# A change to a kernel

A Trainium2 kernel in raw Bass. Each change is traced through the code before it is run; then its result is given, and at the end why.

## The inputs

From the reference program:

~~~python
D_MODEL = 1024
BATCH = 1
SEQ = 256
DEPTH = 1
HEAD_DIM = 64
D_MIX = D_MODEL
MOBA_HEADS = (D_MIX // 2) // HEAD_DIM
NSA_HEADS = (D_MIX // 2) // HEAD_DIM
NSA_KV_GROUPS = 2
MOBA_BLOCK = 256
MOBA_TOPK = 3
MOBA_QCHUNK = 32
NSA_CMP_LEN = 32
NSA_CMP_STRIDE = 16
NSA_CMP_HIDDEN = 256
NSA_SLC_BLOCK = 64
NSA_SLC_TOPN = 16
NSA_WINDOW = 512
NSA_QCHUNK = 64
NSA_N_GATES = 3
REL_BUCKETS = 32
REL_MAX_EXACT = REL_BUCKETS // 2
REL_MAX_DIST = 128
N_BIAS_HEADS = MOBA_HEADS + NSA_HEADS
D_FF = 2816
RMS_EPS = 1e-6
PROJ_SIZES = (MOBA_HEADS * HEAD_DIM,) * 3 + (NSA_HEADS * HEAD_DIM,) + (NSA_KV_GROUPS * HEAD_DIM,) * 6 + (NSA_HEADS * NSA_N_GATES,)
D_IN_PROJ = sum(PROJ_SIZES)
PROJ_SPLITS = tuple(int(s) for s in np.cumsum(PROJ_SIZES)[:-1])
DEPTH_2 = 2
CHUNK = 64
N_MEM = 256
MIX_WIDTH = (D_MODEL * 3) // 4
N_MIX_HEADS = MIX_WIDTH // HEAD_DIM
MEM_WIDTH = D_MODEL - MIX_WIDTH
N_MEM_HEADS = MEM_WIDTH // HEAD_DIM
DECAY_LORA = 64
AAA_LORA = 64
GATE_LORA = 128
def setup_inputs(seed=0):
    out = dict(first_inputs(seed))
    for name, value in second_inputs(seed + 1).items():
        if name != "x":
            out[name + "_2"] = value
    return out
def setup_inputs(seed=0):
    import zlib
    import numpy as np
    out = dict(_drawn_inputs(seed))
    spreads = {}
    factors = {'norm_mix': 2.929,
     'cmp_pos_k': 4.331,
     'norm_ffn2': 2.804,
     'rwkv_w_up_2': 8.0,
     'rwkv_k_k_2': 4.895,
     'rwkv_k_a_2': 2.915,
     'rwkv_lnx_g_2': 8.0,
     'rwkv_lnx_b_2': 8.0}
    for name, (base, spread) in spreads.items():
        noise = np.random.default_rng([zlib.crc32(name.encode()), seed]).standard_normal(out[name].shape)
        drawn = base * np.exp(spread * noise) if base else spread * noise
        out[name] = __import__('jax').numpy.asarray(drawn.astype(out[name].dtype))
    for name, factor in factors.items():
        out[name] = (out[name] * factor).astype(out[name].dtype)
    return out
~~~

## The kernel

This version passes the check below. Parts that the changes do not touch are left out, as marked.

~~~python
import math
from contextlib import ExitStack
import numpy as np
import concourse.bass as bass
from concourse import mybir
F32 = mybir.dt.float32
F32R = mybir.dt.float32r
ALU = mybir.AluOpType
ACT = mybir.ActivationFunctionType
AX = mybir.AxisListType
NT = 256
DM = 1024
NF = 22
NRAW = 4
NHL = 3
UW = 2048
BIG = 1e30
ALPHA = 4.0 ** 0.25
DECAY = math.exp(-0.5)
C_ID, C_TRI, C_KEEP, C_NEG, C_BLK, C_BLK2 = 0, 128, 256, 384, 512, 640
C_MLT, C_MLE, C_LEV, C_SCAN, C_I64, C_ONES, C_FLIP = 642, 706, 770, 1154, 1410, 1474, 1602
C_END = C_FLIP
C_SEL = C_FLIP + 128
C_ALL = C_SEL + 72 + 768
# ... lines 25 to 31 stand in the diff
class Queue:
    def __init__(self, engine, sem):
        self.engine, self.sem, self.n, self.seen, self.last = engine, sem, 0, {}, None
    def wait(self, *toks):
        for t in toks:
            if t is None:
                continue
            if isinstance(t, list):
                self.wait(*t)
                continue
            sem, value = t
            if self.seen.get(id(sem), 0) < value:
                self.seen[id(sem)] = value
                self.engine.wait_ge(sem, value)
    def __call__(self, fn, *toks):
        self.wait(*toks)
# ... lines 48 to 50 left out
    def quiet(self, fn):
        self.last = fn(self.engine)
    def mark(self):
        self.n += 1
        self.last.then_inc(self.sem, 1)
        return (self.sem, self.n)
def program(nc, ctx, ws, cst, vec, base, relx, gains, x_in, mem_in, lora, gup, lnx, w2, out, stop=None, dump=None):
    def sb(name, shape, dt=F32):
# ... lines 59 to 70 left out
    cs = sb("cs", [128, C_END])
    vc = sb("vc", [128, V_END])
    sm = sb("sm", [128, 256])
    AR = sb("AR", [128, 20992])
    P = [ctx.enter_context(nc.psum_tensor(f"P{i}", [128, 512], F32)) for i in range(8)]
    T = Queue(nc.tensor, sem("s_T"))
    V = Queue(nc.vector, sem("s_V"))
    S = Queue(nc.scalar, sem("s_S"))
    G = Queue(nc.gpsimd, sem("s_G"))
    Y = Queue(nc.sync, sem("s_Y"))
    counts, sent = {}, {}
    def dma(q, o, i, s, *toks):
        q.wait(*toks)
        counts[id(s)] = counts.get(id(s), 0) + 16
        q.quiet(lambda e: e.dma_start(o, i).then_inc(s, 16))
# ... lines 86 to 98 left out
    t_load, t_hi, t_lo, t_done = {}, {}, {}, {}
    st = {"dma": 0, "hi": 0, "split": 0, "take": 0}
# ... lines 101 to 113 left out
    def split_hi(v):
        while st["hi"] <= v and st["hi"] < nu:
            u = st["hi"]
            st["hi"] += 1
            if not kinds[u]:
                continue
            i = int(sidx[u])
            slot = i % NHL
            free = t_done[split_units[i - NHL]] if i >= NHL else None
            pump()
            r, h = raw[u % NRAW], whi[slot]
            t_hi[u] = S(lambda e: e.activation(h[:, :], r[:, :], ACT.Copy), t_load[u], free)
    def split(v):
        while st["split"] <= v and st["split"] < nu:
# ... lines 128 to 134 left out
            free = t_done[split_units[i - NHL]] if i >= NHL else None
# ... lines 136 to 139 left out
    def reach(ahead):
        v = st["take"]
        for j in range(v + 1, min(v + ahead + 1, nu)):
            if kinds[j]:
                i = int(sidx[j])
                if i >= NHL and split_units[i - NHL] not in t_done:
                    break
            v = j
        return v
    def take(ahead=2):
        u = st["take"]
        split(u)
        split(reach(ahead))
        st["take"] += 1
        pump()
        if not kinds[u]:
            return u, raw[u % NRAW], None, t_load[u]
        slot = int(sidx[u]) % NHL
        return u, whi[slot], wlo[slot], t_lo[u]
    def done(u, tok):
        t_done[u] = tok
        pump()
    pf = [[] for _ in range(8)]
    ring = {"i": 0, "over": list(range(8))}
    def bank():
        ring["i"] += 1
        b = ring["over"][ring["i"] % len(ring["over"])]
        T.wait(*pf[b])
        pf[b] = []
        return b
    def mm(o, l, r, start=True, stop=True):
        T.quiet(lambda e: e.matmul(o, l, r, start=start, stop=stop, skip_group_check=True))
# ... lines 172 to 175 left out
    def tr(o, i, n=128, base=0):
        T.quiet(lambda e: e.transpose(o, i, cs[base:base + n, C_ID + base:C_ID + base + n]))
# ... lines 178 to 192 left out
    XN = AR[:, 0:2048].rearrange("p (a n) -> p a n", a=2)
    SL = AR[:, 2048:2560].rearrange("p (a n) -> p a n", a=2)
    HF = AR[:, 2560:3072].rearrange("p (a n) -> p a n", a=2)
# ... lines 196 to 209 left out
    def norm_step(t_acc, scale, t_gain):
        t0, tm, t1, t3, toks = {}, {}, {}, {}, []
# ... lines 212 to 224 left out
        for a in range(2):
# ... lines 226 to 233 left out
            t4 = V(lambda e: e.reciprocal(sm[:, 10 + a:11 + a], sm[:, 6 + a:7 + a]), t3)
# ... lines 235 to 243 left out
    xt = {"free": None}
    def turn(src, toks, banks=(4, 5, 6, 7), ks=range(8), by_quarter=True):
        ready, banks, n, last = [[], []], list(banks), 0, []
        ks = list(ks)
        for a in range(2):
            for g in range(0, len(ks), 4):
                kk = ks[g:g + 4]
                need = toks[a][g // 4] if by_quarter else toks[a]
                b = banks[n % len(banks)]
                n += 1
                T.wait(*pf[b], need, k_cst)
                for j, k in enumerate(kk):
                    tr(P[b][:, j * 128:(j + 1) * 128], src(a, k))
                t0 = T.mark()
                last.append(t0)
                w = len(kk) * 128
                pv = P[b][:, 0:w].rearrange("p (k n) -> p k n", k=len(kk))
                oh = xth[:, kk[0]:kk[0] + len(kk), a * 128:(a + 1) * 128]
                ol = xtl[:, kk[0]:kk[0] + len(kk), a * 128:(a + 1) * 128]
                t1 = S(lambda e, pv=pv, oh=oh: e.activation(oh, pv, ACT.Copy), t0, xt["free"])
                t2 = V(lambda e, pv=pv, oh=oh, ol=ol: e.tensor_tensor(ol, pv, oh.bitcast(F32), ALU.subtract), t1, xt["free"])
                pf[b] = [t1, t2]
                ready[g // 4] += [t1, t2]
        return ready, last
    def tiles(t):
        return lambda a, k: t[:, a, k * 128:(k + 1) * 128]
    arena = {"free": []}
    def ffn(t_xt, filler=None):
        lo, sl_free, hf_free, hh_free = {}, {}, {}, {}
        first = {"v": True}
        def gate_up(f):
            u, wh, wl, tw = take()
            b = 4 + f % 3
            T.wait(tw, t_xt[0], *pf[b])
            for s in range(2):
                for k in range(8):
                    if k == 4:
                        T.wait(t_xt[1])
# ... lines 282 to 288 left out
            t2 = V(lambda e: e.tensor_tensor(HF[:, i, :], P[b][:, NT:2 * NT], SL[:, i, :], ALU.mult), t1, hf_free.get(f - 2))
            sl_free[f] = t2
            pf[b] = [t1, t2]
            t3 = S(lambda e: e.activation(hh[:, j, :], HF[:, i, :], ACT.Copy), t2, hh_free.get(f - 3))
            t4 = V(lambda e: e.tensor_tensor(hl[:, j, :], HF[:, i, :], hh[:, j, :].bitcast(F32), ALU.subtract), t3)
# ... lines 294 to 296 left out
        def down(j):
            u, wh, wl, tw = take(2 if j < NF // 2 - 1 else 1)
            T.wait(tw)
            last = j == NF // 2 - 1
            ta = []
# ... lines 302 to 316 left out
        for j in range(NF // 2):
# ... lines 318 to 325 left out
            if filler is not None:
                filler(j)
        arena["free"] = []
        return t
    def residual(t_acc, scale):
        toks = []
        for a in range(2):
            r = []
            for h in range(2):
                xs = x[:, a, h * 512:(h + 1) * 512]
                t = V(lambda e, xs=xs, b=2 * a + h: e.scalar_tensor_tensor(out=xs, in0=P[b][:, :], scalar=scale, in1=xs,
                                                                          op0=ALU.mult, op1=ALU.add), t_acc[a], t_alpha["v"])
# ... lines 338 to 342 left out
    def scale_x(scale, *toks):
        t_alpha["v"] = [G(lambda e, a=a: e.tensor_scalar(x[:, a, :], x[:, a, :], ALPHA / scale, None, ALU.mult), *toks)
                        for a in range(2)]
    def proj_cols(n_units, evac):
        for n in range(n_units):
            u, wh, wl, tw = take()
            b = bank()
            T.wait(tw)
            for s in range(2):
                for k in range(8):
                    c = (s * 8 + k) * 128
                    mm3(P[b][:, s * NT:(s + 1) * NT], wh[:, c:c + 128], wl[:, c:c + 128],
                        xth[:, k, :], xtl[:, k, :], k == 0, k == 7)
            t = T.mark()
            done(u, t)
# ... lines 358 to 364 stand in the diff
            u, wh, wl, tw = take()
            T.wait(tw)
            for k in range(per):
                kk = n * per + k
                for a in range(2):
                    mm3(P[bb[a]][:, 0:width], xth[:, kk, a * 128:(a + 1) * 128], xtl[:, kk, a * 128:(a + 1) * 128],
# ... lines 371 to 396 stand in the diff
        sb_, pb_ = {}, {}
        nL = len(L)
        def wd(u):
            return [(0, 128), (128, 256)] if u["bias"] is not None else [(0, 256), (256, 256)]
        def s0(i):
            u = units[i]
            b = rs[i % len(rs)]
            T.wait(*pf[b], u["need"])
            for a in range(2):
                o, w = wd(u)[a]
                mm(P[b][:, o:o + w], u["q"][:, a * 128:(a + 1) * 128], u["k"][:, 0:w])
            tS[i] = T.mark()
            sb_[i] = b
        def s1(i):
            u, b, r = units[i], sb_[i], i % nL
            ex, tm = [], []
            for a in range(2):
                o, w = wd(u)[a]
                m = mx[:, 4 * (i % 4) + a:4 * (i % 4) + a + 1]
                if u["bias"] is not None:
                    bi = u["bias"][:, 128:256] if a == 0 else u["bias"]
                    tm.append(V(lambda e, o=o, w=w, m=m, bi=bi: e.tensor_tensor_reduce(
                        L[r][:, o:o + w], P[b][:, o:o + w], bi, 1.0, -3e38, ALU.add, ALU.max, m), tS[i], tE.get(i - nL)))
                else:
                    tm.append(V(lambda e, o=o, w=w, m=m: e.tensor_reduce(m, P[b][:, o:o + w], AX.X, ALU.max), tS[i],
# ... lines 422 to 424 left out
            for a in range(2):
                o, w = wd(u)[a]
                src = L[r] if u["bias"] is not None else P[b]
                ex.append(S(lambda e, a=a, o=o, w=w, src=src: e.activation(
                    Pr[r][:, o:o + w], src[:, o:o + w], ACT.Exp, bias=nm[:, a:a + 1], scale=1.0,
# ... lines 430 to 447 left out
        def s3(i):
# ... lines 449 to 451 left out
            if i == 0:
                T.wait(*pf[OB[0]], *pf[OB[1]])
# ... lines 454 to 472 left out
    def run(steps, n=None):
        if n is None:
            for _ in steps:
                pass
        else:
            for _ in range(n):
                next(steps, None)
# ... lines 480 to 482 left out
    CB = AR[:, 20352:20592].rearrange("p (h a n) -> p h a n", h=8, a=2)
# ... lines 484 to 492 left out
    t_xt, t_tr = turn(tiles(XN), t_xn)
# ... lines 494 to 497 left out
    t1 = V(lambda e: e.tensor_copy(VALS, P[b][0:16, :]), t)
    pf[b] = [t1]
    dist = nc.dram_tensor("by_distance", (16, 512), F32).ap()
    t2 = dma(G, dist[:, :], VALS, s_dist[0], t1)
    k_hank = dma(G, HANK, bass.AP(dist.tensor, 0, [[1, 128], [512, 16], [1, 384]]), s_dist[1], t2)
    t_bias = []
    def bias_part(r):
# ... lines 505 to 510 left out
        else:
            for a in range(2):
                c = 159 - 128 * a
                mm(P[7][:, a * 120:(a + 1) * 120], FLIP, HANK[:, 8:16, c:c + 225:16])
            t = T.mark()
            t1 = S(lambda e: e.activation(CB, P[7][:, 0:240].rearrange("p (a h n) -> p h a n", a=2, h=8), ACT.Copy), t)
        pf[7] = [t1]
        t_bias.append(t1)
    t_g = load_gains([1], t_xn)
    t_acc = ffn(t_xt, lambda j: bias_part(j - 2) if j > 1 else None)
    t_x = residual(t_acc, 0.5)
    if stop == "ffn1":
        return dump(locals())
    t_xn = rms(t_x, t_g, t_tr)
    t_xt, t_tr = turn(tiles(XN), t_xn)
    def ar(a, n, s=None):
        v = AR[:, a:a + n]
        return v if s is None else v.rearrange(*s[0], **s[1])
    QA = ar(7168, 1024, (("p (j t) -> p j t",), dict(j=4)))
    KA = ar(8192, 1024, (("p (j t) -> p j t",), dict(j=4)))
    QB = ar(9216, 1024, (("p (j t) -> p j t",), dict(j=4)))
    KS2 = ar(10240, 512, (("p (g t) -> p g t",), dict(g=2)))
    KW2 = ar(10752, 512, (("p (g t) -> p g t",), dict(g=2)))
    VA = ar(11264, 1024, (("p (a c) -> p a c",), dict(a=2)))
    VG = ar(12288, 560, (("p (a c) -> p a c",), dict(a=2)))
    KV = ar(12848, 512, (("p (s t) -> p s t",), dict(s=2)))
    KSW = ar(13360, 512, (("p (s t) -> p s t",), dict(s=2)))
    X2 = ar(13872, 1024, (("p (s g t) -> p s g t",), dict(s=2, g=2)))
    BK = ar(14896, 960, (("p (s l g n) -> p s l g n",), dict(s=2, l=16, g=2)))
    LR = [ar(15856 + 384 * i, 384) for i in range(3)]
    PR = [ar(17008 + 384 * i, 384) for i in range(3)]
    PT = [ar(18160 + 384 * i, 384) for i in range(3)]
    HD = ar(19312, 120, (("p (s m n) -> p s m n",), dict(s=2, m=2)))
    KC2 = ar(19432, 30)
    VC = ar(19464, 128, (("p (g d) -> p g d",), dict(g=2)))
    W2 = ar(19592, 384)
    O = ar(0, 2048, (("p (a n) -> p a n",), dict(a=2)))
    CL = ar(2048, 240, (("p (h a n) -> p h a n",), dict(h=8, a=2)))
    CP = ar(2304, 240, (("p (h a n) -> p h a n",), dict(h=8, a=2)))
    CT = ar(13872, 2048)
    MX = sm[:, 32:48]
    DEN = sm[:, 48:112]
    GT = sm[:, 112:160]
    CMX = sm[:, 160:176]
    CDEN = sm[:, 176:192]
    RD = sm[:, 192:256]
    k_w2 = dma(G, W2, w2[:, :], s_w2)
    tq = {}
    def copy_to(dst, scale, key, w=2):
        def evac(n, b, t):
            o = dst[:, 2 * n:2 * n + 2, :]
            src = P[b][:, :].rearrange("p (s t) -> p s t", s=2)
            if n % 2 == 0:
                k = S(lambda e: e.activation(o, src, ACT.Copy, scale=scale), t)
            else:
                k = V(lambda e: e.tensor_scalar(o, src, scale, None, ALU.mult), t)
# ... lines 567 to 590 stand in the diff
        t2 = dma(G, dst[0:64, 1, :], KSW[64:128, s, :], s_dup[2 * i + 1], tq["ksw"])
        t3 = G(lambda e, dst=dst, s=s: e.tensor_copy(dst[0:64, 0, :], KSW[0:64, s, :]), tq["ksw"])
        t4 = G(lambda e, dst=dst, s=s: e.tensor_copy(dst[64:128, 1, :], KSW[64:128, s, :]), tq["ksw"])
        dups.append([t1, t2, t3, t4])
    xk = []
    for s in range(2):
        t1 = dma(G, X2[64:128, s, 0, 0:255], KV[0:64, s, 1:256], s_dup[4 + 2 * s], tq["kv"])
        t2 = dma(G, X2[0:64, s, 1, :], KV[64:128, s, :], s_dup[5 + 2 * s], tq["kv"])
        t3 = G(lambda e, s=s: e.tensor_copy(X2[0:64, s, 0, :], KV[0:64, s, :]), tq["kv"])
        t4 = G(lambda e, s=s: e.tensor_copy(X2[64:128, s, 1, 0:255], KV[64:128, s, 1:256]), tq["kv"])
        xk.append([t1, t2, t3, t4])
    t_bk = []
    for s in range(2):
        for g in range(2):
            base_ap = X2[:, s, g, :]
            src = bass.AP(base_ap.tensor, base_ap.offset, [list(base_ap.ap[0]), [2, 16], [16, 15]])
# ... lines 607 to 693 stand in the diff
            o, j, g = 64 * (h % 2), h // 2, h // 4
            if which == 0:
                u = dict(q=QA[o:o + 64, j, :], k=KA[o:o + 64, j, :], v=lambda s, h=h: VA[:, s, h * 64:(h + 1) * 64],
                         bias=BIAS[:, h, :], need=[tq["qa"], tq["ka"], t_bias], needv=tq["va"])
            else:
                kk = (KS2, KW2)[which - 1]
                u = dict(q=QB[o:o + 64, j, :], k=kk[o:o + 64, g, :],
                         v=lambda s, g=g: VG[:, s, (which - 1) * 128 + g * 64:(which - 1) * 128 + g * 64 + 64],
                         bias=BIAS[:, 8 + h, :], need=[tq["qb"], dups[which - 1]], needv=tq["vg"])
# ... lines 703 to 742 stand in the diff
    arena["free"] = [t_tr]
    t_xn = rms(t_x, t_g, t_tr)
    t_xt, t_tr = turn(tiles(XN), t_xn)
    MK = ar(19968, 512, (("p (j m) -> p j m",), dict(j=2)))
    MV = ar(20480, 512, (("p (a c) -> p a c",), dict(a=2)))
    MEM = ar(3072, 2048, (("p (a n) -> p a n",), dict(a=2)))
    k_mem = dma(G, MEM, mem_in.rearrange("(a p) n -> p a n", p=128), s_mem, t_om, t_prev)
    t_g = load_gains([3], t_xn)
    t_acc = ffn(t_xt, lambda j: tq.setdefault("mem", turn(tiles(MEM), [[k_mem] * 2] * 2, (5, 7, 6, 4))) if j == 9 else None)
    t_x = residual(t_acc, 0.5)
    if stop == "ffn2":
        return dump(locals())
    T.wait(tq["mem"][0])
    t_xn = rms(t_x, t_g, t_tr)
    proj_cols(1, lambda n, b, t: tq.setdefault("mk", [S(lambda e: e.activation(
        MK, P[b][:, :].rearrange("p (j m) -> p j m", j=2), ACT.Copy), t)]))
    proj_rows(256, 1, lambda a, b, t: [tq.setdefault(f"mv{a}", S(lambda e: e.activation(
        MV[:, a, :], P[b][:, 0:256], ACT.Copy), t))])
    xt["free"] = t_done[st["take"] - 1]
    t_xt, t_tr = turn(tiles(XN), t_xn)
# ... lines 763 to 765 left out
    arena["free"] = [t_x, t_tr]
    if stop == "mem":
        return dump(locals())
    def mem_attention(MQ, t_mq, ocols, Pm, Tm, t_free, out_, rs, rp):
        us = []
        for h in range(4):
            o = 64 * (h % 2)
            us.append(dict(q=MQ[o:o + 64, h // 2, :], k=MK[o:o + 64, h // 2, :],
                           v=lambda s, h=h: MV[:, s, h * 64:(h + 1) * 64], bias=None,
                           need=[t_mq, tq["mk"]], needv=[tq["mv0"], tq["mv1"]], col=h * 64, slot=h, hold=[t_free]))
        res = []
        for _ in attend(us, Pm, Pm, Tm, MX, DEN, (6, 7), res, rs, rp):
            if not res:
                yield
        tpv, tes = res
        k1 = V(lambda e: e.reciprocal(DEN[:, 0:8], DEN[:, 0:8]), tes)
        for a in range(2):
            cf = DEN[:, 0:8].rearrange("p (h a) -> p a h", a=2)[:, a, :].unsqueeze(2).to_broadcast([128, 4, 64])
# ... lines 784 to 790 left out
    t_acc = ffn(t_xt)
    t_x = norm_step(t_acc, 0.5, t_g)
    t_xt, t_tr = turn(tiles(x), t_x)
# ... lines 794 to 796 left out
    SL_ = [ar(1536 * i, 1536) for i in range(13)]
# ... lines 798 to 802 left out
    GUP, LORA, MQ = gflat[:, 0:768], gflat[:, 768:1536], gflat[:, 1536:2048].rearrange("p (j t) -> p j t", j=2)
    k_gup = dma(G, GUP, gup[:, :], s_gup, t_x)
    k_lora = dma(G, LORA, lora[:, :], s_lora, t_x)
    R, K, VT = pairs(SL_[0]), pairs(SL_[1]), pairs(SL_[7])
    LT = SL_[10].rearrange("p (j t) -> p j t", j=6)
    OM = sm[:, 192:212]
    OKA = sm[:, 212:218]
    WL = sm[:, 112:136]
    BON = sm[:, 136:160]
    t_om = G(lambda e: e.tensor_scalar(OM, vc[:, V_MU:V_MU + 20], -1.0, 1.0, ALU.mult, ALU.add), t_x, k_vec)
    t_oka = G(lambda e: e.tensor_scalar(OKA, vc[:, V_KA:V_KA + 6], -1.0, 1.0, ALU.mult, ALU.add), t_x, k_vec)
    tz = {}
    def shifted(dst, first, n, b, t):
        last, first_ = [], []
        for s in range(2):
            i = 2 * n + s
            d = dst[:, i, :]
            src = P[b][:, s * NT:(s + 1) * NT]
            om = OM[:, first + i:first + i + 1]
            first_.append(S(lambda e: e.activation(d, src, ACT.Copy, scale=om), t, t_om, t_acc))
        for s in range(2):
            i = 2 * n + s
            d = dst[:, i, :]
            src = P[b][:, s * NT:(s + 1) * NT]
# ... lines 827 to 835 left out
    SQ = pairs(SL_[12])
    t_ld, t_a, t_c, t_sq, t_rn = {}, {}, {}, {}, []
    t_mat, t_kr = {}, {}
    KR = AR[:, 8 * 1536:10 * 1536].rearrange("p (j c s t) -> p j c s t", j=6, c=4, s=2)
# ... lines 840 to 854 left out
        t1 = V(lambda e: e.tensor_scalar(NRM[0], P[5][0:12, 0:NT], 1e-24, None, ALU.max), t)
        pf[5] = [t1]
        t2 = S(lambda e: e.activation(NRM[1], NRM[0], ACT.Sqrt), t1)
# ... lines 858 to 871 left out
        pf[b] = [t_rn[-1]]
    def low_rank(j):
        b, b2 = bank(), bank()
# ... lines 875 to 878 left out
        t1 = S(lambda e: e.activation(LD[:, j, :], P[b][:, 0:NT], ACT.Sigmoid, bias=vc[:, V_W0 + j:V_W0 + j + 1]), t)
        t2 = S(lambda e: e.activation(A[:, j, :], P[b2][:, 0:NT], ACT.Sigmoid, bias=vc[:, V_A0 + j:V_A0 + j + 1]), t)
        pf[b], pf[b2] = [t1], [t2]
# ... lines 882 to 884 left out
    def keys(j):
        ka, ok = vc[:, V_KA + j:V_KA + j + 1], OKA[:, j:j + 1]
# ... lines 887 to 889 left out
        t1 = V(lambda e: e.tensor_scalar(TP[:, j, :], A[:, j, :], ka, ok, ALU.mult, ALU.add), t_a[j], t_oka, t_rn)
        t2 = V(lambda e: e.tensor_tensor(K[:, j, :], K[:, j, :], TP[:, j, :], ALU.mult), t1)
        t3 = V(lambda e: e.scalar_tensor_tensor(out=SQ[:, j, :], in0=R[:, j, :], scalar=rk, in1=K[:, j, :],
                                                op0=ALU.mult, op1=ALU.mult), t2, tz[j], t_rn)
        t4 = G(lambda e: e.tensor_tensor(A[:, j, :], A[:, j, :], KK[:, j, :], ALU.mult), t1, t_rn)
        t_k[j], t_sq[j], t_a[j] = t2, t3, t4
    def decayed(j):
        t1 = S(lambda e: e.activation(TP[:, j, :], Cc[:, j, :], ACT.Exp, scale=-1.0), t_c[j], t_k[j])
        t2 = V(lambda e: e.tensor_tensor(A[:, j, :], A[:, j, :], TP[:, j, :], ALU.mult), t1, t_a[j])
        t3 = V(lambda e: e.tensor_tensor(K[:, j, :], K[:, j, :], TP[:, j, :], ALU.mult), t1, t_k[j], t_sq[j])
        t4 = G(lambda e: e.tensor_tensor(LD[:, j, :], Cc[:, j, :], LD[:, j, :], ALU.subtract), t_c[j])
        t5 = S(lambda e: e.activation(Cc[:, j, :], Cc[:, j, :], ACT.Exp), t1, t4)
        t6 = S(lambda e: e.activation(LD[:, j, :], LD[:, j, :], ACT.Exp), t4)
        t7 = V(lambda e: e.tensor_tensor(KR[:, j, :, 1, :], ch(R[:, j, :]), ch(Cc[:, j, :]), ALU.mult), t5, tz[j])
        t8 = V(lambda e: e.tensor_tensor(KR[:, j, :, 0, :], ch(KK[:, j, :]), ch(LD[:, j, :]), ALU.mult), t6, t_rn)
        t9 = G(lambda e: e.tensor_copy(WL[:, 4 * j:4 * j + 4], Cc[:, j, 63:NT:64]), t5)
        t_mat[j] = [t2, t3]
        t_kr[j] = [t7, t8, t9]
    T.wait(t_xt)
# ... lines 909 to 939 left out
    W = [SL_[2][:, 512 * i:512 * i + 512] for i in range(3)] + [SL_[10][:, 512:1024]]
    att = mem_attention(MQ, tq["mq"], [gflat[:, 1536:1792], gflat[:, 1792:2048]], W[0:2], W[2:4], [t_acc], t_memo, [4], [5])
# ... lines 942 to 956 left out
    def by_tokens(src, dst, toks, free=None):
        res = []
# ... lines 959 to 982 left out
    pf[b] = [t_bon]
# ... lines 984 to 986 left out
    AT, CT_, RBT, RKT, X, XT, T1, AM = (blocks(SL_[i]) for i in (5, 6, 7, 12, 10, 11, 4, 1))
    def flat(t):
        return t.rearrange("p q h t -> p (q h) t")
    t_at, t_ct, t_rb, t_rk = {}, {}, {}, {}
# ... lines 991 to 1015 left out
    t_bt, _ = by_tokens(A, Bt, [t_mat[j][0] for j in range(6)], t_kr)
# ... lines 1017 to 1040 left out
        pf[b] = [tx[g]]
# ... lines 1042 to 1093 left out
    for q in range(2):
        bb = [bank(), bank()]
        T.wait(list(t_ct.values()), t_vt)
# ... lines 1097 to 1129 left out
        bb = [bank(), bank()]
# ... lines 1131 to 1135 left out
        t1 = V(lambda e: e.tensor_copy(uu[:, 0:512], P[bb[0]][o:o + 64, :]), t, t_invp)
        t2 = S(lambda e: e.activation(uu[:, 512:768], P[bb[1]][o:o + 64, 0:256], ACT.Copy), t, t_invp)
        pf[bb[0]], pf[bb[1]] = [t1], [t2]
# ... lines 1139 to 1156 left out
        bb = [bank(), bank()]
# ... lines 1158 to 1163 left out
        t1 = S(lambda e: e.activation(ot[:, 0:512], P[bb[0]][o:o + 64, :], ACT.Copy), t, t_invp)
        t2 = S(lambda e: e.activation(ot[:, 512:768], P[bb[1]][o:o + 64, 0:256], ACT.Copy), t, t_invp)
        pf[bb[0]], pf[bb[1]] = [t1], [t2]
        res = [t1, t2]
# ... lines 1168 to 1181 left out
        bb = [bank(), bank()]
# ... lines 1183 to 1186 left out
        k1 = S(lambda e, a=a, bb=bb: e.activation(GK[:, a, 0:512], P[bb[0]][:, :], ACT.Copy), t, t_cvp)
        k2 = V(lambda e, a=a, bb=bb: e.tensor_copy(GK[:, a, 512:768], P[bb[1]][:, 0:256]), t, t_cvp)
        pf[bb[0]], pf[bb[1]] = [k1], [k2]
# ... lines 1190 to 1204 left out
        t1 = V(lambda e, ov=ov, mean=mean: e.tensor_reduce(mean, ov, AX.X, ALU.add), tq["out"], t_memo)
        t2 = V(lambda e, mean=mean: e.tensor_scalar(mean, mean, 1.0 / 64, None, ALU.mult), t1)
        t3 = V(lambda e, ov=ov, mean=mean: e.tensor_tensor(ov, ov, wide(mean), ALU.subtract), t2)
        t4 = S(lambda e, ov=ov, sqv=sqv: e.activation(sqv, ov, ACT.Square), t3, t_or)
        t5 = V(lambda e, sqv=sqv, var=var: e.tensor_reduce(var, sqv, AX.X, ALU.add), t4)
        t6 = V(lambda e, var=var: e.tensor_scalar(var, var, 1.0 / 64, 64e-5, ALU.mult, ALU.add), t5)
        t7 = S(lambda e, var=var: e.activation(var, var, ACT.Sqrt), t6)
        t8 = V(lambda e, var=var: e.reciprocal(var, var), t7)
        t9 = V(lambda e, ov=ov, var=var: e.tensor_tensor(ov, ov, wide(var), ALU.mult), t8)
# ... lines 1214 to 1216 left out
        t_heads.append([V(lambda e, a=a: e.tensor_tensor(OUT[:, a, :], OUT[:, a, :], GK[:, a, :], ALU.mult), t12, t_gk), t_memo])
# ... lines 1218 to 1223 left out
    t_xt, t_tr = turn(heads_tiles, t_heads, by_quarter=False)
    t_g = load_gains([6, 7], t_tr)
    t_acc = out_proj(t_xt)
    t_x = norm_step(t_acc, 1.0, t_g)
    arena["free"] = [t_tr]
    t_xt, t_tr = turn(tiles(x), t_x)
# ... lines 1230 to 1233 left out
    t_acc = ffn(t_xt)
    t_x = norm_step(t_acc, 0.5, t_g)
    t_xt, t_tr = turn(tiles(x), t_x)
# ... lines 1237 to 1240 left out
    t_acc = ffn(t_xt)
    t_x = norm_step(t_acc, 0.5, t_g)
    t_xt, t_tr = turn(tiles(x), t_x)
# ... lines 1244 to 1257 left out
    T.wait(t_xt)
# ... lines 1259 to 1274 left out
        t_m.append(G(lambda e, o=o: e.tensor_scalar(MN[:, o:o + 128], keep, -1.0, None, ALU.mult), t_acc))
        t_m.append(G(lambda e, o=o: e.tensor_copy(MB_[:, o:o + 128], neg), t_acc))
# ... lines 1277 to 1284 left out
    OUT = rows(SL_[10])
# ... lines 1286 to 1297 left out
        t1 = S(lambda e: e.activation(NA[r], NA[r], ACT.Exp, scale=-1.0), tN[h])
        tL[h] = S(lambda e: e.activation(NA[r], NA[r], ACT.Ln, bias=1.0, scale=1.0), t1)
    def st_b(h):
        b, r = 4 + h % 2, h % 3
        t1 = V(lambda e: e.scalar_tensor_tensor(out=LK[r], in0=P[b][:, 0:384], scalar=0.0, in1=NA[r],
                                                op0=ALU.max, op1=ALU.add), tL[h], tE2.get(h - 3))
        pf[b] = [t1]
        tK[h] = V(lambda e: e.tensor_tensor(LK[r], LK[r], MN, ALU.mult), t1, t_m)
        b2 = 6 + h % 2
        T.wait(*pf[b2], tK[h], k_cst)
# ... lines 1308 to 1314 left out
    def st_c(h):
        b2, r = 6 + h % 2, h % 3
# ... lines 1317 to 1340 left out
    for a in range(2):
        k1 = V(lambda e, a=a: e.tensor_copy(OUT[:, a, 0:512], P[OB4[a][0]][:, :]), tP[11], t_acc)
# ... lines 1343 to 1346 left out
    W = [AR[:, 11 * 1536 + 512 * i:11 * 1536 + 512 * i + 512] for i in range(6)]
# ... lines 1348 to 1352 left out
    t_xt, t_tr = turn(heads_tiles, t_heads, by_quarter=False)
    t_g = load_gains([12, 13], t_tr)
    t_acc = out_proj(t_xt)
    t_x = norm_step(t_acc, 1.0, t_g)
    arena["free"] = [t_tr]
    t_xt, t_tr = turn(tiles(x), t_x)
    scale_x(0.5, t_tr)
    t_g = load_gains([14, 15], t_x)
    t_acc = ffn(t_xt)
    t_x = norm_step(t_acc, 0.5, t_g)
    t_out = dma(Y, out.rearrange("(a p) n -> p a n", p=128), x[:, :, :], s_out, t_x)
    Y.wait(t_out, list(sent.values()))
# ... lines 1365 to 1401 left out
def by_rows(w, cols, k0, k1):
    a = w.reshape(8, 128, -1)[k0:k1, :, cols].transpose(1, 0, 2).reshape(128, -1)
    return np.pad(a, ((0, 0), (0, UW - a.shape[1])))
def lay_out(i):
    units = []
    def pair(a, b):
        units.append(np.concatenate([a, b], axis=1))
    def ffn(wg, wu, wd):
        order = [("g", 0), ("g", 1)]
        for j in range(NF // 2):
            if j < NF // 2 - 1:
                order.append(("g", 2 * j + 2))
            order.append(("d", j))
            if j < NF // 2 - 1:
                order.append(("g", 2 * j + 3))
        for kind, n in order:
            if kind == "g":
                cols = slice(128 * n, 128 * n + 128)
                pair(by_cols(wg, cols), by_cols(wu, cols))
            else:
                units.append(wd.reshape(NF // 2, 2, 128, DM)[n].transpose(1, 0, 2).reshape(128, UW))
    def tiles(w, starts):
# ... lines 1424 to 1449 stand in the diff
    units.append(by_rows(w, slice(256, 512), 0, 8))
    ffn(i["ffn1_w_gate_2"][0], i["ffn1_w_up_2"][0], i["ffn1_w_down_2"][0])
    tiles(i["rwkv_w_in_2"][0], [128 * t for t in range(6, 12)] + [2304, 2432] + [128 * t for t in range(6)] + [2560, 2688]
          + [128 * t for t in range(12, 18)])
    square(i["w_out_2"][0])
    ffn(i["ffn2_w_gate_2"][0], i["ffn2_w_up_2"][0], i["ffn2_w_down_2"][0])
    ffn(i["ffn1_w_gate_2"][1], i["ffn1_w_up_2"][1], i["ffn1_w_down_2"][1])
    w = i["sb_w_in_2"][0]
    tiles(w, [128 * t for t in range(12)] + [2304, 2432])
    for k in (0, 4):
        units.append(by_rows(w, slice(1536, 2048), k, k + 4))
    units.append(by_rows(w, slice(2048, 2304), 0, 8))
    square(i["w_out_2"][1])
    ffn(i["ffn2_w_gate_2"][1], i["ffn2_w_up_2"][1], i["ffn2_w_down_2"][1])
    assert len(units) == len(unit_kinds())
    ws = np.stack(units)
# ... lines 1466 to 1497 left out
~~~

## The check

Each version is built for the chip and then run in the instruction-level simulator with its race detector on. The run must end, and the outputs must be finite and agree with the reference within bounds. A version can fail by a data race, a semaphore race, a deadlock, NaN or inf, wrong values, a read of memory that it has not written, or a refusal by the build. The simulator fills memory that was never written with NaN and refuses most reads of bytes that still belong to an earlier tile. The race detector takes semaphore waits and drains, with what follows from them, as order. Queue order serves between TensorE's matmuls and transposes, except in the row-tile case below; on another engine it does not order a compute instruction's write after an earlier compute instruction's read, whatever the distance. It also counts as data races, when nothing orders them, two engines on one PSUM bank and 32-partition quadrant, reads included; two matmuls from different row tiles of one tiling mode into one bank and quadrant; and two Pool instructions in which different Q7 cores both read or both write the same 16 partitions, the cores being counted from each operand's start partition. A wait on an engine's compute instruction covers its earlier compute instructions. Most reads of SBUF or PSUM bytes last written under another tensor's name are refused, padding included.

## Change 1, to the kernel above

~~~diff
--- before.py
+++ after.py
@@ -25,7 +25,7 @@
 V_MU, V_W0, V_A0, V_KK, V_KA, V_RK, V_PK, V_PV, V_END = 0, 20, 26, 32, 38, 44, 50, 66, 82
 def unit_kinds():
     ffn = [True] * 33
-    mixer1 = [True] * 12 + [False] * 4 + [True] * 4
+    mixer1 = [True] * 6 + [True, False] * 4 + [True] * 6
     rwkv = [True] * 11 + [True] * 4
     sb = [True] * 10 + [True] * 4
     return ffn + mixer1 + ffn + [True] * 2 + ffn + rwkv + ffn + ffn + sb + ffn
@@ -358,7 +358,7 @@
             pf[b] = evac(n, b, t)
             if st["take"] < nu:
                 split_hi(reach(2))
-    def proj_rows(width, n_units, evac):
+    def proj_rows(width, n_units, evac, between=None):
         bb = [bank(), bank()]
         per = 8 // n_units
         for n in range(n_units):
@@ -371,26 +371,40 @@
                         wh[:, k * width:(k + 1) * width], wl[:, k * width:(k + 1) * width], kk == 0, kk == 7)
             t = T.mark()
             done(u, t)
+            if between is not None and n < n_units - 1:
+                split_hi(reach(2))
+                between()
         for a in range(2):
             pf[bb[a]] = evac(a, bb[a], t)
-    def out_proj(t_xt):
-        for n in range(4):
-            u, wh, wl, tw = take(2 if n < 3 else 1)
-            T.wait(tw, t_xt)
+    def out_steps(t_xt, order, res):
+        for n in order:
+            last = n == order[-1]
+            u, wh, wl, tw = take(1 if last else 2)
+            T.wait(tw)
             for i, a in ((0, 0), (1, 0), (0, 1), (1, 1)):
                 k = 2 * n + i
+                T.wait(t_xt[k // 4])
                 for h in range(2):
-                    if k == 0:
+                    if (n, i) == (order[0], 0):
                         T.wait(*pf[2 * a + h])
                     c = i * DM + h * 512
                     mm3(P[2 * a + h][:, :], xth[:, k, a * 128:(a + 1) * 128], xtl[:, k, a * 128:(a + 1) * 128],
-                        wh[:, c:c + 512], wl[:, c:c + 512], k == 0, k == 7)
+                        wh[:, c:c + 512], wl[:, c:c + 512], (n, i) == (order[0], 0), last and i == 1)
                 if (i, a) == (1, 0):
                     ta = T.mark()
+                    if not last:
+                        yield
             t = T.mark()
             done(u, t)
-        xt["free"] = t
-        return [ta, t]
+            if last:
+                xt["free"] = t
+                res += [ta, t]
+            yield
+    def out_proj(t_xt):
+        res = []
+        for _ in out_steps(t_xt, (0, 1, 2, 3), res):
+            pass
+        return res
     def attend(units, L, Pr, Pt, mx, den, OB, res, rs, rp):
         n = len(units)
         tS, tE, tT, tC, tPV = {}, {}, {}, {}, {}
@@ -567,24 +581,19 @@
             tq.setdefault(key, []).append(k)
             return [k]
         return evac
-    T.wait(t_xt)
-    proj_cols(2, copy_to(QA, 0.125, "qa"))
-    proj_cols(2, copy_to(KA, 1.0, "ka"))
     def evac_va(a, b, t):
         k = S(lambda e: e.activation(VA[:, a, :], P[b][:, :], ACT.Copy), t)
         tq.setdefault("va", []).append(k)
         return [k]
-    proj_rows(512, 2, evac_va)
-    proj_cols(2, copy_to(QB, 0.125, "qb"))
-    proj_cols(1, copy_to(KV, 1.0, "kv"))
-    proj_cols(1, copy_to(KSW, 1.0, "ksw"))
     def evac_vg(a, b, t):
         k = V(lambda e: e.tensor_copy(VG[:, a, 0:256], P[b][:, 0:256]), t)
         k2 = S(lambda e: e.activation(GT[:, a * 24:(a + 1) * 24], P[b][:, 256:280], ACT.Sigmoid), k)
         tq.setdefault("vg", []).extend([k, k2])
         return [k, k2]
-    proj_rows(280, 2, evac_vg)
-    xt["free"] = t_done[st["take"] - 1]
+    T.wait(t_xt)
+    ring["over"] = [0, 1]
+    proj_cols(1, copy_to(KV, 1.0, "kv"))
+    proj_cols(1, copy_to(KSW, 1.0, "ksw"))
     dups = []
     for i, (dst, s) in enumerate(((KS2, 0), (KW2, 1))):
         t1 = dma(G, dst[64:128, 0, :], KSW[0:64, s, :], s_dup[2 * i], tq["ksw"])
@@ -607,87 +616,115 @@
             pos = vc[:, V_PK + 16 * s:V_PK + 16 * s + 16].unsqueeze(2).to_broadcast([128, 16, 15])
             t_bk.append(V(lambda e, s=s, g=g, src=src, pos=pos: e.tensor_tensor(BK[:, s, :, g, :], src, pos, ALU.add),
                           xk[s], k_vec))
-    t_hd = []
-    for s in range(2):
-        b0, b1 = bank(), bank()
-        bb = [b0, b1]
-        for half in range(2):
-            u, w, _, tw = take()
-            T.wait(tw, t_bk)
-            for l in range(8):
-                lp = half * 8 + l
-                for m in range(2):
-                    mm(P[bb[m]][:, 0:30], w[:, l * 256 + m * 128:l * 256 + m * 128 + 128],
-                       BK[:, s, lp, :, :].rearrange("p g n -> p (g n)"), lp == 0, lp == 15)
+    proj_rows(280, 2, evac_vg)
+    proj_cols(2, copy_to(QB, 0.125, "qb"))
+    HT = ar(2560, 512, (("p (s n) -> p s n",), dict(s=2)))
+    TM = ar(2560, 512)
+    t_hd, t_htp = [], []
+    def compress(s, half):
+        b = 4 + s
+        u, w, _, tw = take()
+        T.wait(tw, t_bk)
+        if half == 0:
+            T.wait(*pf[b])
+        for l in range(8):
+            lp = half * 8 + l
+            mm(P[b][0:30, 0:256], BK[:, s, lp, :, :].rearrange("p g n -> p (g n)"), w[:, l * 256:(l + 1) * 256],
+               lp == 0, lp == 15)
+        t = T.mark()
+        done(u, t)
+        if half == 1:
+            pf[b] = [S(lambda e: e.activation(HT[0:30, s, :], P[b][0:30, 0:256], ACT.Silu), t, t_tr)]
+    def compressed(s):
+        b = 4 + s
+        T.wait(*pf[b])
+        for m in range(2):
+            T.quiet(lambda e: e.transpose(P[b][:, 30 * m:30 * m + 30], HT[0:30, s, 128 * m:128 * m + 128],
+                                          cs[0:30, C_ID:C_ID + 30]))
+        t = T.mark()
+        t_htp.append(t)
+        k = V(lambda e: e.tensor_copy(HD[:, s, :, :], P[b][:, 0:60].rearrange("p (m n) -> p m n", m=2)), t)
+        pf[b] = [k]
+        t_hd.append(k)
+    t_kc, t_ct, t_o = [], [], []
+    def compressed_attention():
+        ring["over"], over = [6, 7], ring["over"]
+        b = bank()
+        T.wait(t_hd, k_w2)
+        for m in range(2):
+            mm(P[b][:, 0:30], W2[:, m * 128:(m + 1) * 128], HD[:, 0, m, :], m == 0, m == 1)
+        for g in range(2):
+            for m in range(2):
+                mm(P[b][0:15, 64 + 64 * g:128 + 64 * g], HD[:, 1, m, g * 15:(g + 1) * 15],
+                   W2[:, 256 + m * 64:256 + (m + 1) * 64], m == 0, m == 1)
+        t = T.mark()
+        t1 = V(lambda e: e.tensor_copy(KC2, P[b][:, 0:30]), t)
+        t2 = V(lambda e: e.tensor_copy(VC[0:15, :, :], P[b][0:15, 64:192].rearrange("p (g d) -> p g d", g=2)), t)
+        pf[b] = [t1, t2]
+        t_kc.extend([t1, t2])
+        ring["over"] = over
+        yield
+        ring["over"] = [6, 7]
+        b2 = [bank(), bank()]
+        T.wait(t_kc, tq["qb"])
+        for h in range(8):
+            o = 64 * (h % 2)
+            for a in range(2):
+                c = (h // 2 * 2 + a) * 15
+                mm(P[b2[h % 2]][:, c:c + 15], QB[o:o + 64, h // 2, a * 128:(a + 1) * 128],
+                   KC2[o:o + 64, 15 * (h // 4):15 * (h // 4) + 15])
+        t = T.mark()
+        t1 = []
+        for i in range(2):
+            t1.append(V(lambda e: e.tensor_tensor(CL[:, i:8:2, :, :],
+                                                  P[b2[i]][:, 0:120].rearrange("p (h a n) -> p h a n", h=4, a=2),
+                                                  CB[:, i:8:2, :, :], ALU.add), t, t_bias, t_tr))
+            pf[b2[i]] = [t1[-1]]
+        ring["over"] = over
+        CLv = CL.rearrange("p h a n -> p (h a) n")
+        CPv = CP.rearrange("p h a n -> p (h a) n")
+        t2 = V(lambda e: e.tensor_reduce(CMX, CLv, AX.X, ALU.max), t1)
+        t3 = V(lambda e: e.tensor_scalar(CMX, CMX, -1e20, None, ALU.max), t2)
+        t4 = V(lambda e: e.tensor_tensor(CLv, CLv, CMX.unsqueeze(2).to_broadcast([128, 16, 15]), ALU.subtract), t3)
+        yield
+        t5 = S(lambda e: e.activation(CPv, CLv, ACT.Exp), t4)
+        t6 = V(lambda e: e.tensor_reduce(CDEN, CPv, AX.X, ALU.add), t5)
+        t7 = V(lambda e: e.tensor_scalar(CDEN, CDEN, 1e-30, None, ALU.max), t6)
+        t8 = V(lambda e: e.reciprocal(CDEN, CDEN), t7)
+        t9 = V(lambda e: e.tensor_tensor(CDEN.rearrange("p (h a) -> p a h", a=2), CDEN.rearrange("p (h a) -> p a h", a=2),
+                                         GTv[:, :, :, 0], ALU.mult), t8, tq["vg"])
+        yield
+        for q4 in range(4):
+            ring["over"] = [6, 7]
+            b = bank()
+            ring["over"] = over
+            T.wait(t5)
+            for j in range(4):
+                i = 4 * q4 + j
+                tr(P[b][0:15, j * 128:(j + 1) * 128], CPv[:, i, :])
             t = T.mark()
-            done(u, t)
-        for m in range(2):
-            k = S(lambda e, s=s, m=m, b=bb[m]: e.activation(HD[:, s, m, :], P[b][:, 0:30], ACT.Silu), t)
-            pf[bb[m]] = [k]
-            t_hd.append(k)
-    b = bank()
-    T.wait(t_hd, k_w2)
-    for m in range(2):
-        mm(P[b][:, 0:30], W2[:, m * 128:(m + 1) * 128], HD[:, 0, m, :], m == 0, m == 1)
-    for g in range(2):
-        for m in range(2):
-            mm(P[b][0:15, 64 + 64 * g:128 + 64 * g], HD[:, 1, m, g * 15:(g + 1) * 15],
-               W2[:, 256 + m * 64:256 + (m + 1) * 64], m == 0, m == 1)
-    t = T.mark()
-    t1 = V(lambda e: e.tensor_copy(KC2, P[b][:, 0:30]), t)
-    t2 = V(lambda e: e.tensor_copy(VC[0:15, :, :], P[b][0:15, 64:192].rearrange("p (g d) -> p g d", g=2)), t)
-    pf[b] = [t1, t2]
-    t_kc = [t1, t2]
-    b2 = [bank(), bank()]
-    T.wait(t_kc, tq["qb"])
-    for h in range(8):
-        o = 64 * (h % 2)
+            t_ct.append(S(lambda e, b=b, q4=q4: e.activation(CT[0:15, q4 * 512:(q4 + 1) * 512], P[b][0:15, :], ACT.Copy), t,
+                          t_w1))
+            pf[b] = [t_ct[-1]]
+            if q4 % 2:
+                yield
+        ring["over"] = [6, 7]
+        ob = [bank(), bank()]
+        ring["over"] = over
+        T.wait(t_ct, t_kc)
+        for h in range(8):
+            for a in range(2):
+                i = 2 * h + a
+                mm(P[ob[a]][:, h * 64:(h + 1) * 64], CT[0:15, i * 128:(i + 1) * 128], VC[0:15, h // 4, :])
+        t = T.mark()
         for a in range(2):
-            c = (h // 2 * 2 + a) * 15
-            mm(P[b2[h % 2]][:, c:c + 15], QB[o:o + 64, h // 2, a * 128:(a + 1) * 128], KC2[o:o + 64, 15 * (h // 4):15 * (h // 4) + 15])
-    t = T.mark()
-    t1 = []
-    for i in range(2):
-        t1.append(V(lambda e: e.tensor_tensor(CL[:, i:8:2, :, :], P[b2[i]][:, 0:120].rearrange("p (h a n) -> p h a n", h=4, a=2),
-                                              CB[:, i:8:2, :, :], ALU.add), t, t_bias, t_tr))
-        pf[b2[i]] = [t1[-1]]
-    CLv = CL.rearrange("p h a n -> p (h a) n")
-    CPv = CP.rearrange("p h a n -> p (h a) n")
-    t2 = V(lambda e: e.tensor_reduce(CMX, CLv, AX.X, ALU.max), t1)
-    t3 = V(lambda e: e.tensor_scalar(CMX, CMX, -1e20, None, ALU.max), t2)
-    t4 = V(lambda e: e.tensor_tensor(CLv, CLv, CMX.unsqueeze(2).to_broadcast([128, 16, 15]), ALU.subtract), t3)
-    t5 = S(lambda e: e.activation(CPv, CLv, ACT.Exp), t4)
-    t6 = V(lambda e: e.tensor_reduce(CDEN, CPv, AX.X, ALU.add), t5)
-    t7 = V(lambda e: e.tensor_scalar(CDEN, CDEN, 1e-30, None, ALU.max), t6)
-    t8 = V(lambda e: e.reciprocal(CDEN, CDEN), t7)
-    GTv = GT.rearrange("p (a h c) -> p a h c", a=2, c=3)
-    t9 = V(lambda e: e.tensor_tensor(CDEN.rearrange("p (h a) -> p a h", a=2), CDEN.rearrange("p (h a) -> p a h", a=2),
-                                     GTv[:, :, :, 0], ALU.mult), t8, tq["vg"])
-    t_ct = []
-    for q4 in range(4):
-        b = bank()
-        T.wait(t5)
-        for j in range(4):
-            i = 4 * q4 + j
-            tr(P[b][0:15, j * 128:(j + 1) * 128], CPv[:, i, :])
-        t = T.mark()
-        t_ct.append(S(lambda e, b=b, q4=q4: e.activation(CT[0:15, q4 * 512:(q4 + 1) * 512], P[b][0:15, :], ACT.Copy), t,
-                      t_done[st["take"] - 1]))
-        pf[b] = [t_ct[-1]]
-    ob = [bank(), bank()]
-    T.wait(t_ct, t_kc)
-    for h in range(8):
-        for a in range(2):
-            i = 2 * h + a
-            mm(P[ob[a]][:, h * 64:(h + 1) * 64], CT[0:15, i * 128:(i + 1) * 128], VC[0:15, h // 4, :])
-    t = T.mark()
-    t_o = []
-    for a in range(2):
-        cf = CDEN.rearrange("p (h a) -> p a h", a=2)[:, a, :].unsqueeze(2).to_broadcast([128, 8, 64])
-        k = V(lambda e, a=a, cf=cf: e.tensor_tensor(O[:, a, 512:1024].rearrange("p (h d) -> p h d", h=8),
-                                                    P[ob[a]][:, :].rearrange("p (h d) -> p h d", h=8), cf, ALU.mult), t, t9, t_tr)
-        pf[ob[a]] = [k]
-        t_o.append(k)
+            cf = CDEN.rearrange("p (h a) -> p a h", a=2)[:, a, :].unsqueeze(2).to_broadcast([128, 8, 64])
+            k = V(lambda e: e.tensor_tensor(TM.rearrange("p (h d) -> p h d", h=8),
+                                            P[ob[a]][:, :].rearrange("p (h d) -> p h d", h=8), cf, ALU.mult),
+                  t, t9, t_nsa[0], t_nsa[1])
+            pf[ob[a]] = [k]
+            t_nsa[a] = V(lambda e: e.tensor_tensor(O[:, a, 512:1024], O[:, a, 512:1024], TM, ALU.add), k)
+        yield
     def heads(which):
         us = []
         for h in range(8):
@@ -703,40 +740,78 @@
             u.update(col=h * 64, slot=8 * which + h)
             us.append(u)
         return us
-    TM = ar(2560, 512)
-    t_prev = t_o
-    for which in range(3):
-        OB = [(6, 7), (4, 5)][which % 2]
-        res = []
-        rest = [b for b in range(8) if b not in OB]
-        run(attend(heads(which), LR, PR, PT, MX, DEN, OB, res, rest[:3], rest[3:]))
-        tpv, tes = res
+    GTv = GT.rearrange("p (a h c) -> p a h c", a=2, c=3)
+    t_nsa = [None, None]
+    def normalise(which, OB, tpv, tes):
         dn = DEN[:, 16 * which:16 * which + 16]
         rd = RD[:, 16 * which:16 * which + 16]
         k1 = V(lambda e: e.reciprocal(rd, dn), tes)
         rv = rd.rearrange("p (h a) -> p a h", a=2)
         if which:
-            k1 = V(lambda e: e.tensor_tensor(rv, rv, GTv[:, :, :, which], ALU.mult), k1)
+            k1 = V(lambda e: e.tensor_tensor(rv, rv, GTv[:, :, :, which], ALU.mult), k1, tq["vg"])
         nt = []
         for a in range(2):
             cf = rv[:, a, :].unsqueeze(2).to_broadcast([128, 8, 64])
             src = P[OB[a]][:, :].rearrange("p (h d) -> p h d", h=8)
-            if which == 0:
-                k = V(lambda e, a=a, cf=cf, src=src: e.tensor_tensor(O[:, a, 0:512].rearrange("p (h d) -> p h d", h=8),
-                                                                     src, cf, ALU.mult), k1, tpv, t_tr)
+            if which < 2:
+                dst = O[:, a, 0:512] if which == 0 else O[:, a, 512:1024]
+                k = V(lambda e: e.tensor_tensor(dst.rearrange("p (h d) -> p h d", h=8), src, cf, ALU.mult), k1, tpv, t_tr)
                 nt.append(k)
             else:
-                k = V(lambda e, cf=cf, src=src: e.tensor_tensor(TM.rearrange("p (h d) -> p h d", h=8), src, cf, ALU.mult),
-                      k1, tpv, t_prev, nt)
-                nt.append(V(lambda e, a=a: e.tensor_tensor(O[:, a, 512:1024], O[:, a, 512:1024], TM, ALU.add), k))
+                k = V(lambda e: e.tensor_tensor(TM.rearrange("p (h d) -> p h d", h=8), src, cf, ALU.mult),
+                      k1, tpv, t_htp, t_nsa[0], t_nsa[1])
+                t_nsa[a] = V(lambda e: e.tensor_tensor(O[:, a, 512:1024], O[:, a, 512:1024], TM, ALU.add), k)
+                nt.append(t_nsa[a])
             pf[OB[a]] = [k]
-        if which == 0:
-            t_om = nt
-        else:
-            t_prev = nt
-    t_xt, t_tr = turn(tiles(O), [[t_om[a], t_prev[a]] for a in range(2)], by_quarter=False)
+        return nt
+    res = []
+    att = attend(heads(1), LR, PR, PT, MX, DEN, (6, 7), res, [2], [3])
+    dst = [copy_to(QA[:, 0:2, :], 0.125, "qa"), copy_to(QA[:, 2:4, :], 0.125, "qa"),
+           copy_to(KA[:, 0:2, :], 1.0, "ka"), copy_to(KA[:, 2:4, :], 1.0, "ka")]
+    for n in range(4):
+        proj_cols(1, dst[n])
+        run(att, 1)
+        compress(n // 2, n % 2)
+        if n == 2:
+            compressed(0)
+        run(att, 2 if n % 2 else 1)
+    compressed(1)
+    t_w1 = t_done[st["take"] - 1]
+    run(att)
+    t_nsa = normalise(1, (6, 7), *res)
+    res = []
+    att = attend(heads(2), LR, PR, PT, MX, DEN, (4, 5), res, [2], [3])
+    cmp = compressed_attention()
+    def some():
+        for _ in range(3):
+            run(att, 1)
+            run(cmp, 1)
+    run(att, 1)
+    proj_rows(512, 2, evac_va, some)
+    xt["free"] = t_done[st["take"] - 1]
+    ring["over"] = list(range(8))
+    some()
+    run(cmp)
+    run(att)
+    normalise(2, (4, 5), *res)
+    t_xo, t_tr2 = turn(tiles(O), [[t] * 2 for t in t_nsa], (0, 1), range(4, 8))
+    t_xo = [None, t_xo[0]]
+    res, acc = [], []
+    att = attend(heads(0), LR, PR, PT, MX, DEN, (6, 7), res, [4], [5])
+    proj = out_steps(t_xo, (2, 3, 0, 1), acc)
+    run(att, 3)
+    for n in range(4):
+        run(proj, 1)
+        run(att, 1 if n < 3 else 2)
+    run(att)
+    t_om = normalise(0, (6, 7), *res)
+    t_xo2, t_tr = turn(tiles(O), [[t] * 2 for t in t_om], (4, 5), range(0, 4))
+    t_xo[0] = t_xo2[0]
+    t_tr = [t_tr, t_tr2]
+    t_prev = t_nsa
     t_g = load_gains([2], t_xn)
-    t_acc = out_proj(t_xt)
+    run(proj)
+    t_acc = acc
     t_x = residual(t_acc, 1.0)
     if stop == "mix1":
         return dump(locals())
@@ -1424,26 +1499,28 @@
         c = [by_cols(w, slice(s, s + 128)) for s in starts]
         for n in range(0, len(c), 2):
             pair(c[n], c[n + 1])
-    def square(w):
-        for n in range(4):
+    def square(w, order=range(4)):
+        for n in order:
             units.append(w.reshape(4, 2, 128, DM)[n].transpose(1, 0, 2).reshape(128, UW))
     ffn(i["w_ffn1_gate"][0], i["w_ffn1_up"][0], i["w_ffn1_down"][0])
     w = i["w_in"][0]
     t4 = [0, 128, 256, 384]
-    tiles(w, t4)
-    tiles(w, [512 + t for t in t4])
-    for k in (0, 4):
-        units.append(by_rows(w, slice(1024, 1536), k, k + 4))
-    tiles(w, [1536 + t for t in t4])
     tiles(w, [2048, 2176])
     tiles(w, [2304, 2560])
     cols = list(range(2432, 2560)) + list(range(2688, 2840))
     for k in (0, 4):
         units.append(by_rows(w, cols, k, k + 4))
+    tiles(w, [1536 + t for t in t4])
+    w1 = []
     for n in ("cmp_w1_k", "cmp_w1_v"):
         c = i[n][0].reshape(2, 8, 128, 256).transpose(0, 2, 1, 3).reshape(2, 128, UW)
-        units.extend([c[0], c[1]])
-    square(i["w_out"][0])
+        w1 += [c[0], c[1]]
+    for n in range(4):
+        tiles(w, [(0, 256, 512, 768)[n], (128, 384, 640, 896)[n]])
+        units.append(w1[n])
+    for k in (0, 4):
+        units.append(by_rows(w, slice(1024, 1536), k, k + 4))
+    square(i["w_out"][0], (2, 3, 0, 1))
     ffn(i["w_ffn2_gate"][0], i["w_ffn2_up"][0], i["w_ffn2_down"][0])
     w = i["w_mem_kv_2"]
     tiles(w, [0, 128])
~~~

### Trace

1. Hunks in diff order.
- `unit_kinds`: mixer1 becomes 6 split units, four (split, raw) pairs, 6 split units.
- `proj_rows` gains a `between` callback.
- `out_proj` becomes generator `out_steps` over an `order`, banks 0 to 3.
- The projections reorder; `ring["over"]` shrinks to banks 0 and 1.
- `compress`/`compressed` build HD through HT (AR 2560:3072) and banks 4 and 5.
- `compressed_attention` becomes a generator on banks 6 and 7, using CL, CP, CT, TM.
- `normalise` and the schedule interleave three `attend` calls with projections, CT work and the out projection.
- `lay_out` reorders units.

2. Units against takes. `lay_out` emits kv, ksw, two vg, two QB: six. Then come four (QA/KA tile, `w1[n]`) pairs, two va units and `square(..., (2, 3, 0, 1))`. The code takes kv, ksw, vg, QB, then per n `proj_cols(1, ...)` and `compress`, then va, then out order 2, 3, 0, 1. Tile starts are (0,128), (256,384), (512,640), (768,896), matching QA halves then KA halves. The kinds list agrees: 20 entries, False at each w1.

3. Could the raw ring (NRAW = 4) stall on interleaved raw units? After unit u of `proj_cols`, `reach(2)` runs to u+3, whose raw slot belonged to u-1, already passed to `done`. In `between`, `done(u, t)` also precedes `split_hi`. It closes there, as far as printed; `pump` is left out.

4. `compress`: `P[b][0:30, 0:256]` is lhsT BK [128, 30] by rhs w [128, 256], start at lp 0, stop at lp 15. Between the halves, `proj_cols` uses bank 0 or 1, `attend` uses 2, 3, 6, 7, and `compressed(0)`, between the halves for s = 1, uses bank 4, so bank 4+s accumulates undisturbed. Silu waits t; `compressed` does `T.wait(*pf[b])` before transposing HT[0:30] against a 30 by 30 identity. V copies after t. HT is written for rows 0:30 before it is read there. TM shares these bytes; `normalise(2)` waits `t_htp`, and the cmp TM write waits its later T mark, which covers those transposes.

5. `out_steps`: start at `(n, i) == (2, 0)` for both a, stop at n = 1, i = 1. Each non-last n yields twice, so four `run(proj, 1)` calls finish n = 2 and 3, needing only `t_xo[1]`. `t_xo[0]` is None until the second `turn` fills it, before `run(proj)` resumes n = 0. Heads 0 uses 4, 5, 6, 7, away from accumulators 0 to 3. `turn(..., range(4, 8))` puts its tokens in `ready[0]`, which becomes `t_xo[1]`.

6. Names and tokens. `GTv`, `t_nsa` and `t_w1` are assigned before `compressed_attention` runs. `normalise(2)` and the cmp sum both read and set `t_nsa[a]`, so the O adds chain. L and MX reuse across attends follows V's wait on `tes` in `normalise`.

7. Does `ring["over"] = over` restore correctly? `over` was captured as [0, 1]; the caller then sets all eight banks, and the resumed generator puts [0, 1] back. The printed callers take at most two banks at once and wait on `pf`, so this mainly costs speed; other uses of the ring are left out.

8. CT's bytes. `CT = ar(13872, 2048)` covers 13872 to 15920. X2 ends at 14896, BK at 15856, and `LR[0]` is `ar(15856, 384)`. The last 64 columns of CT are therefore the first 64 of LR[0], on partitions 0 to 14. Formerly CT was finished before any head ran. Now `attend(heads(2), LR, ...)` is in flight. Is CT's life kept apart from LR[0]'s?

9. Count the steps. `run(att, 1)` is step 0. The first `some()` runs att 1, 2, 3 and cmp pieces 1, 2, 3 (KC2; CL; CDEN). The second `some()` runs att 4, cmp 4 (q4 0, 1); att 5, cmp 5 (q4 2, 3); att 6, cmp 6 (ob matmuls). The S copy for q4 = 3 writes CT columns 1536 to 2047, LR[0] included, between att steps 5 and 6. The ob matmul with i = 15 reads CT 1920:2048 after step 6.

10. LR[0] is used by units 0, 3 and 6 (`r = i % nL`). Unit 6 enters at step 6 if one unit enters per step. Its V write `L[r][:, o:o + w]` with o = 0, w = 128 waits only `tS[i], tE.get(i - nL)`, that is tS[6] and tE[3]. tS[6] is a T mark issued before the ob matmuls, so it does not cover their CT reads. Nor does it cover the S copy, which `T.wait(t_ct, t_kc)` orders only later.

11. Could V's queue close this? In cmp 6 V waits t, the ob mark, before writing TM. If s1(6) is issued after cmp 6, that wait holds its LR[0] write behind the CT reads. If s1(6) is issued in step 6, it precedes that wait. The loop calling s0 to s3 is in lines left out. What shows: with one score bank (`rs = [2]`), s1(i) must be issued before s0(i+1), since it releases the bank through `pf`. Either s0(i), s1(i) share a step, or s1(i-1) leads s0(i). The first schedule gives heads(1) 2+3+2+3 = 10 steps for eight units, which fits n + 2, with s1 in s0's step, though a closing `run(att)` follows and leaves this unproved.

12. Under the shared-step form, V writes LR[0][0:15, 0:64] with no order against S's CT copy or T's read of CT. Those bytes could also hold scores instead of exponentials. `t_w1` in the copy protects BK only; no token names LR.

13. The earlier tenant: unit 3's Exp reads LR[0] on S before the CT copy. That copy waits the transposes' mark t. T should by then have waited tE[3] for unit 3's probability transposes, whose lines are left out. The later tenant is the weaker side.

14. Weighing: units, banks 4 and 5, out accumulation and O chaining close. The remaining place is the 64-column overlap of CT with LR[0], safe only if s1 trails s0 by a step. The forecast is a data race between unit 6's score write and the CT copy or ob matmul, with moderate confidence because the loop is unseen.

Verdict before the run: it fails with a data race (chance of passing: 36 in 100).

### Result

The version failed with a data race.

~~~text
RaceCondition: Single-core race (core 0)
WRITE(AR) without proper synchronization with prior op WRITE(AR) which is Activation instruction #171, but this WRITE is only synchronized with Activation instructions through #167.
Prior Instruction I-3200 : ACT Activation wait:S[s_T]>=147 out=[dt.float32@AR_set+15408:[[20992, 15], [1, 512]]] in=[dt.float32@P6_set:[[512, 15], [1, 512]], 0, 1, 0] func=ActivationFunctionType.Copy  update:S[s_S]++1
Current Instruction I-3206 : DVE TENSOR_TENSOR_REDUCE_ADD_MAX wait:S[s_T]>=148 out=[dt.float32@AR_set+15856:[[20992, 128], [1, 128]], dt.float32@sm_set+40:[[256, 128], [1, 1]]] in=[dt.float32@P2_set:[[512, 128], [1, 128]], dt.float32@AR_set+6784:[[20992, 128], [1, 128]], -300000000000000000000000000000000000000, 1] isa_opcode=174 verify=True op_name=TENSOR_TENSOR_REDUCE_ADD_MAX rd1_en=True subdim=0 shape=CustomDveShape.TTSS imm2=0.0 row=1 perf_max=0 stateful=False 
~~~

## Trying a fix

Steps 8 to 12 found it. I-3200 is the q4 = 3 copy, AR 15408 to 15919; I-3206 is unit 6's LR[0] write at 15856. Waiting on `s_T` >= 148 covers Activation #167, not #171. Moving CT down 64 columns ends it at 15856.

~~~diff
--- before.py
+++ after.py
@@ -562,5 +562,5 @@
     CL = ar(2048, 240, (("p (h a n) -> p h a n",), dict(h=8, a=2)))
     CP = ar(2304, 240, (("p (h a n) -> p h a n",), dict(h=8, a=2)))
-    CT = ar(13872, 2048)
+    CT = ar(13808, 2048)
     MX = sm[:, 32:48]
     DEN = sm[:, 48:112]
@@ -705,5 +705,5 @@
             t = T.mark()
             t_ct.append(S(lambda e, b=b, q4=q4: e.activation(CT[0:15, q4 * 512:(q4 + 1) * 512], P[b][0:15, :], ACT.Copy), t,
-                          t_w1))
+                          t_w1, dups))
             pf[b] = [t_ct[-1]]
             if q4 % 2:
~~~

CT now spans 13808 to 15855, so no LR[0] byte is shared and neither the CT copies nor the ob matmuls can meet unit 6's scores. Its first 64 columns fall on the end of KSW, whose readers are the dups, and the copy now waits for them. X2 and BK stay behind `t_w1`. The main risk is another race that this one hid in the interleaved attends or the out projection, whose loops are partly left out. Chance of passing: 80 in 100.

The patched version passed the check.

The passing run confirms that separating CT from `LR[0]` clears the race and that nothing behind it trips the check; the patched version was not run on a chip. The patch cures the fault and keeps the interleaving. `dups` was not tested alone and likely adds no order: s0 in heads(2) already makes TensorE wait `dups[1]`, and the copy waits a later TensorE mark.

## Why change 1 failed

Engines run their own streams, so bytes shared by two buffers need a wait from the last use of one to the first write of the other. The rule comes from the message; the Trainium skill's architecture overview says unsynchronised access by independent engines to one memory is a real hazard.

Before the change, VectorE's `t_o` products waited for the matmuls that read CT, ahead of any head's score write.

On a chip (not run) the CT matmul could read scores, or the head could read exponentials.

The trace in hindsight. The trace's forecast was right. Steps 8 to 10 decided it: the 64-column overlap, the copy between steps 5 and 6, and unit 6 on `LR[0]`.

Step 12 is false in "`t_w1` in the copy protects BK only". `T.wait(tw, t_bk)` precedes the compress matmuls, and `t_bk` are the reads of X2, so `t_w1` covers X2 (13872 to 14896) as well.

Step 11 rested on the left-out loop of `attend`. The message settles its doubt: the score write was not held behind the matmuls that read CT. Step 13's guess about the earlier tenant on T is not tested by this message, which names the later one.

To carry over. When a change interleaves two phases that ran one after the other, add up the end of every hand-placed buffer of one against the starts of the other's. Each overlap then needs a wait or an explicit drain, its own or one that already implies the order, wherever one buffer's use follows the other's, or a buffer moved clear of it, as `CT` was moved clear of `LR[0]` here.
